# A change to a kernel

A Trainium2 kernel in Tile. Each change is traced through the code before it is run; then its result is given, and at the end why.

## The inputs

From the reference program:

~~~python
D_MODEL = 4096
BATCH = 1
SEQ = 256
DEPTH = 2
N_MEM = 256
REC_WIDTH = 3 * D_MODEL // 4
XA_HEADS = 4
XA_HEAD_DIM = D_MODEL // (4 * XA_HEADS)
XA_WIDTH = XA_HEADS * XA_HEAD_DIM
IN_WIDTH = 2 * REC_WIDTH + 2 * XA_WIDTH
MIX_WIDTH = REC_WIDTH + XA_WIDTH
S5_GROUP = 16
S5_GROUPS = REC_WIDTH // S5_GROUP
S5_STATE = 64
S5_DT_MIN = 1e-3
S5_DT_MAX = 1e-1
LRU_BLOCK = 256
LRU_BLOCKS = REC_WIDTH // LRU_BLOCK
LRU_C = 8.0
CONV_W = 4
N_MIXERS = 2
N_A = (DEPTH + 1) // 2
N_B = DEPTH // 2
EPS = 1e-6
kernel_name = 'hybrid_s5_rglru_memxattn_sandwich'
~~~

The reference program's inputs, by name, type and shape:

~~~text
x: float32 [1, 256, 4096]
mem: float32 [1, 256, 4096]
w_in: float32 [2, 4096, 8192]
w_kv: float32 [2, 4096, 2048]
w_out: float32 [2, 4096, 4096]
pre_norm: float32 [2, 4096]
post_norm: float32 [2, 4096]
mem_norm: float32 [2, 4096]
s5_lam_re: float32 [1, 192, 64]
s5_lam_im: float32 [1, 192, 64]
s5_log_step: float32 [1, 192]
s5_b_re: float32 [1, 192, 64, 16]
s5_b_im: float32 [1, 192, 64, 16]
s5_c_re: float32 [1, 192, 16, 64]
s5_c_im: float32 [1, 192, 16, 64]
s5_d: float32 [1, 3072]
s5_w_glu: float32 [1, 3072, 3072]
s5_b_glu: float32 [1, 3072]
lru_conv_w: float32 [1, 4, 3072]
lru_conv_b: float32 [1, 3072]
lru_w_a: float32 [1, 12, 256, 256]
lru_b_a: float32 [1, 12, 256]
lru_w_x: float32 [1, 12, 256, 256]
lru_b_x: float32 [1, 12, 256]
lru_lam: float32 [1, 3072]
~~~

## The kernel

This version passes the check below. Parts that the changes do not touch are left out, as marked.

~~~python
from collections import deque
from contextlib import ExitStack
import numpy as np
import concourse.bass as bass
import concourse.tile as tile
from concourse import mybir
from concourse._compat import with_exitstack
from concourse.masks import make_identity
F32 = mybir.dt.float32
F32R = mybir.dt.float32r
I32 = mybir.dt.int32
AF = mybir.ActivationFunctionType
ALU = mybir.AluOpType
PSUM = bass.MemoryType.PSUM
DRAM = bass.MemoryType.DRAM
D = 4096
T = 256
E = 3072
XA = 1024
EPS = 1e-6
KD = D // 128
# ... lines 22 to 29 stand in the diff
for _n, _w in (("pre", 2 * KD), ("post", 2 * KD), ("memg", 2 * KD), ("d", KE), ("bglu", KE),
               ("cw", 4 * KE), ("cb", KE), ("ba", KE), ("bx", KE), ("lam", KE)):
    SM[_n] = (_o, _w)
    _o += _w
SM_W = _o
SHAPE = {"n8": (8, 1), "n2": (2, 4), "n4": (4, 2), "w2": (2, 4), "v": (4, 2)}
# ... lines 36 to 44 stand in the diff
        n *= s
    return n
class Trunk:
    def __init__(self, ctx, tc, I, out):
        self.tc, self.nc, self.I, self.out = tc, tc.nc, I, out
        self.ctx = ctx
        self.pe_t = self.dve_t = self.act_t = 0.0
        self.pieces = deque()
        self.due = {}
        self.hooks = {}
        self.step = -6
        self.side = deque()
        self.steps = []
        self.done = set()
        self.fine = False
        self.late = 0
        self.pen = 120
    def _dve(self, c, n=512):
        self.dve_t += c
        if n <= 128 and self.pen:
            if self.pieces:
                self.fill()
            else:
                self.dve_t += self.pen
    def tt(self, out, a, b, op):
        self._dve(1.04 * size(out) + 70, size(out))
        self.nc.vector.tensor_tensor(out=out, in0=a, in1=b, op=op)
    def add(self, out, a, b):
        self.tt(out, a, b, ALU.add)
    def sub(self, out, a, b):
        self.tt(out, a, b, ALU.subtract)
    def mul(self, out, a, b):
        self.tt(out, a, b, ALU.mult)
    def stt(self, out, a, s, b, op0, op1):
        self._dve(1.04 * size(out) + 130, size(out))
        self.nc.vector.scalar_tensor_tensor(out=out, in0=a, scalar=s, in1=b, op0=op0, op1=op1)
    def ts(self, out, a, s1, op0, s2=None, op1=None):
        self._dve(0.55 * size(out) + 70, size(out))
        if op1 is None:
            self.nc.vector.tensor_scalar(out=out, in0=a, scalar1=s1, scalar2=None, op0=op0)
        else:
            self.nc.vector.tensor_scalar(out=out, in0=a, scalar1=s1, scalar2=s2, op0=op0, op1=op1)
# ... lines 87 to 95 left out
    def acopy(self, out, a):
        self.act_t += 0.86 * size(out) + 110
        self.nc.scalar.copy(out=out, in_=a)
    def mm(self, out, lhsT, rhs, start, stop, cost):
        self.pe_t += cost
        self.nc.tensor.matmul(out, lhsT=lhsT, rhs=rhs, start=start, stop=stop)
    def dma(self, out, in_):
        out, in_ = (a.bitcast(F32) if a.dtype == F32R else a for a in (out, in_))
        self.nc.sync.dma_start(out=out, in_=in_)
    def fill(self):
        if self.pieces:
            self.pieces.popleft()()
    def at(self, k, fn):
        self.due.setdefault(max(k, self.step + self.late), deque()).append(fn)
    def hook(self, i, fn):
        self.hooks.setdefault(i, []).append(fn)
    def setup(self):
        tc, ctx = self.tc, self.ctx
        P = lambda name, bufs, **kw: ctx.enter_context(tc.tile_pool(name=name, bufs=bufs, **kw))
        self.cpool = P("const", 1)
        self.wraw = P("wraw", 3)
        self.whi = P("whi", 6)
        self.wlo = P("wlo", 6)
        self.big = P("big", 1)
        self.ev = P("ev", 3)
        self.stp = P("st", 2)
        self.ps_acc = P("psacc", 4, space=PSUM)
        self.ps_x = P("psx", 3, space=PSUM)
        self.ps_m = P("psm", 1, space=PSUM)
        self.pm = self.ps_m.tile([128, 2, T], F32, name="pm")
        self.dram = P("dram", 1, space=DRAM)
# ... lines 127 to 135 stand in the diff
        self.h1 = dt("h1", [KD, 128, T])
        self.qd = [dt(f"qd{i}", [KX, 128, T]) for i in range(2)]
        self.sq = [dt(f"sqd{i}", [KX, 128, T]) for i in range(2)]
        self.kd = [dt(f"kd{i}", [KX, 128, T]) for i in range(2)]
        self.vd = [dt(f"vd{i}", [2, 128, XA]) for i in range(2)]
        c = self.cpool
        self.sm = c.tile([128, SM_W], F32, name="sm")
        self.ones = c.tile([128, 128], F32, name="ones")
        self.ident = c.tile([128, 128], F32, name="ident")
        self.n4sp = c.tile([128, KE], F32, name="n4sp")
        self.acc = c.tile([128, 2, T], F32, name="acc")
        self.rbx = c.tile([128, T], F32, name="rbx")
        self.rbm = c.tile([128, T], F32, name="rbm")
        self.colm = c.tile([128, 2], F32, name="colm")
        self.nc.vector.memset(self.ones, 1.0)
        make_identity(self.nc, self.ident)
# ... lines 152 to 154 left out
    def acc_square(self, src, first):
        sq = self.stp.tile([128, 2, T], F32, name="sq", tag="sq", bufs=1)
        self.act(sq, src, AF.Square)
        if first:
            self.vcopy(self.acc, sq)
        else:
            self.add(self.acc, self.acc, sq)
    def rstd(self, rb, col, when, then=None):
        nc = self.nc
        st = {}
        def s0():
            ps = self.pm[:, 0, :]
# ... lines 167 to 201 left out
    def prep(self, src, gain, layer, dst, ks, square=False, last=False, rb=None, col=None):
        st = self.stp.tile([128, 2, T], F32, name="st", tag="st")
# ... lines 204 to 215 left out
    def prep_phase(self, start, src, gain, layer, dst, square=False, rb=None, col=None, spacing=1):
        def load(c):
            if c >= KD // 2:
                return
            f = self.prep(src, gain, layer, dst(), (2 * c, 2 * c + 1), square, c == KD // 2 - 1, rb, col)
            def go():
                f()
                load(c + 2)
            self.hook(start + int(c * spacing), go)
        self.hook(start - 3, lambda: load(0))
        self.hook(start - 2, lambda: load(1))
    def add_phase(self, name, operand, evac, ks=None, whole=False, ready=lambda kg: True):
        idx = 0
        first = True
        w = self.I["w_" + name]
        for m0, nm, form in FORMS[name]:
            mc, kc = SHAPE[form]
            kk = ks or list(range(KD))
            nkg = len(kk) // kc
            for mg in range(nm // mc):
                grp = {}
                for kg in range(nkg):
                    self.steps.append(dict(w=w, idx=idx, m=m0 + mg * mc, kg=kg, nkg=nkg, grp=grp, mc=mc, kc=kc,
                                           ks=kk[kg * kc:kg * kc + kc], operand=operand, evac=evac, form=form,
                                           whole=whole,
                                           ready=(lambda kg=kg: ready(kg)) if first else (lambda: True)))
                    idx += 1
                first = False
# ... lines 244 to 269 left out
    def mm_step(self, i):
# ... lines 271 to 275 left out
        X = s["operand"]()
        grp, mc, kc, form = s["grp"], s["mc"], s["kc"], s["form"]
        wide = form == "w2"
        if s["kg"] == 0:
            n = 2 if form == "v" else mc if wide else mc // 2
            grp["acc"] = [self.ps_acc.tile([128, 2, T], F32, name="acc", tag="acc") for _ in range(n)]
        acc = grp["acc"]
# ... lines 283 to 324 left out
            def add(m):
                self.add(t[:, m, :], t[:, m, :], acc[m][:, 0, :])
# ... lines 327 to 344 left out
    def run_side(self):
        while self.side and self.dve_t < self.pe_t and self.act_t < self.pe_t:
            self.late = 1
            try:
                if next(self.side[0]) == "wait":
# ... lines 350 to 354 left out
    def run(self):
        n = len(self.steps)
        i = -5
        while i < n or self.due or self.side:
            self.step += 1
            for f in self.hooks.pop(i, ()):
                f()
            q = self.due.pop(self.step, None)
            while q:
                q.popleft()()
                self.fill()
                if not q:
                    q = self.due.pop(self.step, None)
            if not 0 <= i < n or self.steps[i]["ready"]():
# ... lines 369 to 372 left out
                w = i + 4
            else:
                self.pe_t += 2616
                w = -1
            self.dve_t = max(self.dve_t, self.pe_t - 2200)
            self.act_t = max(self.act_t, self.pe_t - 2200)
            self.run_side()
            while self.pieces:
                self.fill()
            self.load_w(w)
    def e(self, tag, dt=F32):
# ... lines 384 to 391 stand in the diff
        self.at(self.step + 2, c)
    def ev_silu(self, dst):
        def f(m, ps):
            g, sg = self.e("e1"), self.e("e2")
            o = self.ev.tile([128, T], F32, name="e3", tag="e3", bufs=2)
            self.mul(g, ps, self.rbx)
            self.act(sg, g, AF.Sigmoid)
            self.at(self.step + 1, lambda: self.mul(o, g, sg))
            self.at(self.step + 2, lambda: self.dma(dst[m], o))
        return f
    def ev_row(self, dst, rb):
        def f(m, ps):
            o = self.e("e1")
            self.mul(o, ps, rb)
            self.at(self.step + 2, lambda: self.dma(dst[m], o))
        return f
    def ev_v(self, dst, tag="sq"):
        def f(half, n, ps):
            o = self.stp.tile([128, 2, T], F32, name=tag, tag=tag, bufs=1 if tag == "sq" else 2).rearrange("p a b -> p (a b)")
            self.act(o, ps, AF.Identity, scale=self.colm[:, n:n + 1])
            self.dma(dst[n, :, half * 512:half * 512 + 512], o)
        return f
    def put_mixed(self, X, k, y):
        self.acopy(X[:, 0, k, :], y)
        self.at(self.step + 1, lambda: self.sub(X[:, 1, k, :], y, X[:, 0, k, :].bitcast(F32)))
    def ev_glu(self, m, ps):
        st = self.stp.tile([128, 2, T], F32, name="st", tag="st")
        self.dma(st[:, 0, :], self.gF[m])
        self.dma(st[:, 1, :], self.sil[m])
        sg, y = self.e("e1"), self.e("e2")
        self.act(sg, ps, AF.Sigmoid, bias=self.small("bglu", m))
# ... lines 423 to 428 left out
        ps = accs[i]
# ... lines 430 to 465 left out
    def boundary(self):
        self.B = self.big.tile([128, 2, KD, T], F32R, name="Bhn", tag="B")
        rb = self.rbx.unsqueeze(1).to_broadcast([128, 2, T])
        for c in range(KD // 2):
            r = {}
            def f0(c=c, r=r):
                o = self.bdl.pop(c)
                h = self.bd.tile([128, 2, T], F32, name="bh", tag="bh", bufs=4)
                r["h"] = h
                self.mul(h, o, rb)
                self.nc.gpsimd.dma_start(out=h, in_=self.I["x"][2 * c:2 * c + 2].rearrange("k p t -> p k t"),
                                         accum_op=ALU.add)
                self.boundary_load(c + 2)
            def f1(c=c, r=r):
                for j in range(2):
                    k = 2 * c + j
                    self.act(self.B[:, 0, k, :], r["h"][:, j, :], AF.Identity, scale=self.small("pre", KD + k))
                r["sq"] = self.bd.tile([128, 2, T], F32, name="bs", tag="bs", bufs=1)
                self.act(r["sq"], r["h"], AF.Square)
            def f2(c=c, r=r):
                h = r["h"]
                for j in range(2):
                    k = 2 * c + j
                    self.stt(self.B[:, 1, k, :], h[:, j, :], self.small("pre", KD + k),
                             self.B[:, 0, k, :].bitcast(F32), ALU.mult, ALU.subtract)
                if c == 0:
                    self.vcopy(self.acc, r["sq"])
                else:
                    self.add(self.acc, self.acc, r["sq"])
                for j in range(2):
# ... lines 496 to 502 stand in the diff
    def set_rb(self):
        self.rbx = self.rbx2
        self.bdctx.close()
        self.lru_begin()
    def ev_g1(self, m, ps):
        st = self.stp.tile([128, 2, T], F32, name="st", tag="st")
        self.dma(st[:, 0, :], self.hs[m])
        g, sg = self.e("e1"), self.e("e2")
        self.mul(g, ps, self.rbx)
        self.act(sg, g, AF.Sigmoid)
        def b():
            self.mul(g, g, sg)
            self.mul(g, g, st[:, 0, :])
            self.put_mixed(self.A, m, g)
        self.at(self.step + 1, b)
    def ev_out1(self, m, accs, i):
        if m == 0:
            self.fin = self.big.tile([128, 2, KD, T], F32, name="Bfin", tag="B")
        def out(k, ps, g):
            self.act(self.fin[:, 0, k, :], ps, AF.Identity, scale=g)
            self.dma(self.fin[:, 1, k, :], self.h1[k])
        self.ev_out(1, m, accs, i, out, lambda: self.rstd(None, self.colm2, self.step, then=self.final))
    def final(self):
        k0 = 0
        for c, n in enumerate((4, 4, 4, 4, 4, 4, 4, 2, 2)):
            k = slice(k0, k0 + n)
            k0 += n
            rb = self.pm[:, 0, :].unsqueeze(1).to_broadcast([128, n, T])
# ... lines 531 to 571 left out
    def sincos_gen(self, s, c, th, t):
# ... lines 573 to 595 left out
        self.ts(m1, q, 0.5, ALU.mult, 0.25, ALU.subtract)
# ... lines 597 to 600 left out
        self.stt(c, z, -0.5, c, ALU.mult, ALU.add)
        yield
        self.ts(m1, m1, MAGIC, ALU.subtract)
        self.ts(c, c, 1.0, ALU.add)
        self.stt(m1, m1, -2.0, q, ALU.mult, ALU.add)
        self.ts(m2, m1, -1.0, ALU.mult, 1.0, ALU.add)
# ... lines 607 to 614 left out
        yield
        self.ts(m1, q, 1.5, ALU.is_ge)
        self.ts(z, q, 0.5, ALU.is_ge)
        self.ts(m1, m1, -2.0, ALU.mult, 1.0, ALU.add)
        self.sub(z, z, m2)
        self.mul(s, k, m1)
        self.ts(z, z, -2.0, ALU.mult, 1.0, ALU.add)
        self.mul(c, r, z)
        yield
    def s5(self):
        I, at = self.I, self.at
# ... lines 626 to 645 stand in the diff
        yield "wait"
        self.ts(lr, lr, -1e-4, ALU.min)
        yield from self.exp_gen(dt, th, tmp[0:4] + [ki])
        self.mul(th, li, dt)
        self.mul(t0, lr, dt)
        yield from self.exp_gen(t1, t0, tmp[0:4] + [ki])
# ... lines 652 to 664 stand in the diff
        self.mul(kr, t0, den)
        yield
        self.mul(t0, ai, lr)
        self.mul(t1, nr, li)
# ... lines 669 to 856 stand in the diff
    def s5_a_b(self, region, t0, n):
        tt = slice(t0, t0 + n)
# ... lines 859 to 883 stand in the diff
        else:
            self._dve(130)
    def attention(self, layer, X):
        es = ExitStack()
        ap = es.enter_context(self.tc.tile_pool(name=f"att{layer}", bufs=2))
        L = {}
        def load(h):
            if h >= 4:
                return
            q = ap.tile([128, 2, T], F32, name="q", tag="q")
            k = ap.tile([128, 2, T], F32, name="k", tag="k")
            v = ap.tile([128, 2, T], F32, name="v", tag="v")
            s = ap.tile([128, 2, T], F32, name="s", tag="s")
            for j in range(2):
                self.dma(q[:, j], self.qd[layer][2 * h + j])
                self.dma(k[:, j], self.kd[layer][2 * h + j])
                self.dma(s[:, j], self.sq[layer][2 * h + j])
                self.dma(v[:, j], self.vd[layer][j, :, h * 256:h * 256 + 256])
            L[h] = (q, k, v, s)
        load(0)
        for _ in range(3):
            yield "wait"
        for h in range(4):
            load(h + 1)
            q, k, v, s = L.pop(h)
            ps = self.ps_x.tile([128, 2, T], F32, name="pss", tag="x")
            for l in range(2):
                for j in range(2):
                    self.mm(ps[:, l, :], q[:, j, l * 128:l * 128 + 128], k[:, j, :], j == 0, j == 1, 432)
            yield "wait"
            p = ap.tile([128, 2, T], F32, name="p", tag="p", bufs=1)
# ... lines 915 to 924 left out
            yield "wait"
# ... lines 926 to 928 left out
            yield "wait"
            yield "wait"
# ... lines 931 to 937 left out
            yield "wait"
            self.acopy(pT, pst)
            yield "wait"
            yield "wait"
# ... lines 942 to 945 left out
            yield "wait"
# ... lines 947 to 949 left out
            yield "wait"
# ... lines 951 to 981 left out
    def lru_block(self, b, G):
        lp, at = self.lp, self.at
        L = self.lru[b] = {}
        cw = lambda t, m: self.small("cw", t * KE + m)
        def load():
# ... lines 987 to 989 left out
        def c0():
# ... lines 991 to 1013 left out
        def g1():
# ... lines 1015 to 1046 left out
    def gate_step(self, s):
        L = self.lru[s["idx"]]
        hi, lo = s["hi"], s["lo"]
        ps = [self.ps_x.tile([128, 2, T], F32, name="psg", tag="x") for _ in range(2)]
        L["ps"] = ps
        for g in range(2):
            for m in range(2):
                for k in range(2):
# ... lines 1055 to 1058 left out
                    self.mm(o, wh, xh, k == 0, False, 109)
                    self.mm(o, wh, xl, False, False, 109)
                    self.mm(o, wl, xh, False, k == 1, 109)
        del s["hi"], s["lo"]
        for k, f in L["post"]:
            self.at(self.step + k, f)
    def build(self):
        I, nc = self.I, self.nc
        self.setup()
        c = self.cpool
        self.colm2 = c.tile([128, 2], F32, name="colm2")
        self.rbx2 = c.tile([128, T], F32, name="rbx2")
        self.dma(self.sm, I["small"])
        self.act(self.colm2, self.ones[:, 0:2])
        self.A = self.big.tile([128, 2, KD, T], F32R, name="A", tag="A")
        A, B = (lambda: self.A), (lambda: self.B)
        self.lru = {}
        mark = {}
        self.add_phase("u0", A, self.ev_u0)
        self.add_phase("g0", A, self.ev_silu(self.sil))
        self.add_phase("gq0", A, self.ev_silu(self.sq[0]))
        self.add_phase("q0", A, lambda m, ps: self.ev_row(self.qd[0], self.rbx)(m, ps))
# ... lines 1081 to 1095 stand in the diff
        def ev_u1(m, ps):
            late.append((m, ps))
            if len(late) == 1:
                self.at(self.step, turn)
        def turn():
            if self.rbx is self.rbx2:
                self.ev_row(self.uF, self.rbx)(*late.popleft())
            if late:
                self.at(self.step + 1, turn)
        self.add_phase("u1", B, ev_u1)
        self.add_phase("gq1", B, self.ev_silu(self.sq[1]))
        self.add_phase("q1", B, lambda m, ps: self.ev_row(self.qd[1], self.rbx)(m, ps))
        mark["gate1"] = len(self.steps)
        self.add_phase("g1", B, self.ev_g1)
        gates = [mark["u1"] + 46 + 13 * b for b in range(12)]
        for b in range(12):
            self.steps.insert(gates[b], dict(w=I["w_lru"], idx=b, custom=self.gate_step, ready=lambda: True))
            self.hook(gates[b] - 12, lambda b=b: self.lru_block(b, self.step + 12))
        mark["out1"] = len(self.steps)
        self.add_phase("out1", A, self.ev_out1, ks=list(range(KE, KD)) + list(range(KE)), whole=True,
# ... lines 1116 to 1137 stand in the diff
            start_B()
            while ("v", 0) not in self.done:
                yield "wait"
            yield from self.attention(0, B)
        self.side.append(self.s5())
        self.side.append(att0())
# ... lines 1144 to 1150 stand in the diff
        self.hook(gates[-1] + 12, att1_begin)
        for p in ("out0", "out1"):
            self.hook(mark[p] + 40, lambda: self.act(self.colm2, self.ones[:, 0:2], AF.Sqrt))
        self.mark = mark
        self.run()
@with_exitstack
def kernel_body(ctx: ExitStack, tc: tile.TileContext, I: dict, out: bass.AP):
    with tc.manual_schedule():
        Trunk(ctx, tc, I, out).build()
def lay(w, mc=4, kc=2):
    K, M = w.shape
    a = w.reshape(K // 128 // kc, kc, 128, M // 128 // mc, mc, 128).transpose(3, 0, 2, 1, 4, 5)
    return np.ascontiguousarray(a).reshape(-1, 128, kc * mc * 128)
def cols(v):
    return np.ascontiguousarray(v.reshape(-1, 128).T)
def layout(i):
    A = {k: np.asarray(v) for k, v in i.items()}
    r = {}
    r["x"] = np.ascontiguousarray(A["x"][0].T).reshape(KD, 128, T)
    r["mem"] = np.ascontiguousarray(A["mem"][0].T).reshape(KD, 128, T)
    W = {"glu": A["s5_w_glu"][0]}
    for l in range(2):
        w, kv, o = A["w_in"][l], A["w_kv"][l], A["w_out"][l]
        W[f"u{l}"], W[f"g{l}"] = w[:, :E], w[:, E:2 * E]
        W[f"q{l}"], W[f"gq{l}"] = w[:, 2 * E:2 * E + XA], w[:, 2 * E + XA:]
        W[f"k{l}"], W[f"v{l}"] = kv[:, :XA], kv[:, XA:]
        W[f"out{l}"] = np.concatenate([o[E:], o[:E]], axis=0)
    for n, w in W.items():
        r["w_" + n] = np.concatenate([lay(w[:, m * 128:(m + c) * 128], *SHAPE[f]) for m, c, f in FORMS[n]])
    ga = np.stack([A["lru_w_a"][0], A["lru_w_x"][0]], axis=1)
    ga = ga.reshape(12, 2, 2, 128, 2, 128).transpose(0, 3, 1, 2, 4, 5)
    r["w_lru"] = np.ascontiguousarray(ga).reshape(12, 128, 1024)
    parts = {"pre": cols(A["pre_norm"]), "post": cols(A["post_norm"]), "memg": cols(A["mem_norm"]),
             "d": cols(A["s5_d"]), "bglu": cols(A["s5_b_glu"]), "cw": cols(A["lru_conv_w"]),
             "cb": cols(A["lru_conv_b"]), "ba": cols(A["lru_b_a"]), "bx": cols(A["lru_b_x"]),
             "lam": cols(A["lru_lam"])}
    r["small"] = np.concatenate([parts[n] for n in SM], axis=1)
    pl = lambda v: v.reshape(NT, 128).T
# ... lines 1189 to 1209 stand in the diff
    nc = _bacc.Bacc("TRN2", target_bir_lowering=False, num_devices=1)
    I = {}
    for name, a in arrays.items():
        I[name] = nc.dram_tensor(f"in_{name}", a.shape, mybir.dt.from_np(a.dtype), kind="ExternalInput").ap()
    out = nc.dram_tensor("out_0", (KD, 128, T), F32, kind="ExternalOutput").ap()
    with tile.TileContext(nc) as tc:
        kernel_body(tc, I, out)
    return nc
def kernel(**inputs):
    from concourse.bass_utils import run_bass_kernel_spmd as _run
    arrays = layout(inputs)
    nc = build_nc(arrays)
    r = _run(nc, [{f"in_{k}": v for k, v in arrays.items()}], core_ids=[0])
    o = np.asarray(r.results[0]["out_0"])
    return np.ascontiguousarray(o.reshape(D, T).T).reshape(1, T, D)
~~~

## The check

Each version is built for the chip and then run in the instruction-level simulator with its race detector on. The run must end, and the outputs must be finite and agree with the reference within bounds. A version can fail by a data race, a semaphore race, a deadlock, NaN or inf, wrong values, a read of memory that it has not written, or a refusal by the build. The simulator fills memory that was never written with NaN and refuses most reads of bytes that still belong to an earlier tile. Tile gives a tile its slot at its first write; tiles of one tag take their slots in the order in which the code first writes them, while other ready work may be reordered; a deadlock over slots is found when the kernel is built. The race detector takes semaphore waits and drains, with what follows from them, as order. Queue order serves between TensorE's matmuls and transposes, except in the row-tile case below; on another engine it does not order a compute instruction's write after an earlier compute instruction's read, whatever the distance. It also counts as data races, when nothing orders them, two engines on one PSUM bank and 32-partition quadrant, reads included; two matmuls from different row tiles of one tiling mode into one bank and quadrant; and two Pool instructions in which different Q7 cores both read or both write the same 16 partitions, the cores being counted from each operand's start partition. A wait on an engine's compute instruction covers its earlier compute instructions. Most reads of SBUF or PSUM bytes last written under another tensor's name are refused, padding included.

## Change 1, to the kernel above

~~~diff
--- before.py
+++ after.py
@@ -22,8 +22,8 @@
 KE = E // 128
 KX = XA // 128
 NT = 96
-BT = 48
-TH = T // 2
+L4 = 4
+TQ = T // L4
 MAGIC = 12582912.0
 SM = {}
 _o = 0
@@ -36,9 +36,9 @@
 def blocks(nm, form=None, n=0):
     return ([(0, n, form)] if form else []) + [(n, nm - n, "w2")]
 FORMS = {"u0": [(0, 8, "n8"), (8, 4, "n2"), (12, KE - 12, "w2")], "g0": blocks(KE), "gq0": blocks(KX), "q0": blocks(KX),
-         "k0": blocks(KX, "n4", 4), "v0": [(0, KX, "v")], "k1": blocks(KX, "n4", 4),
+         "k0": blocks(KX, "n4", 4), "v0": [(0, KX, "v")], "k1": blocks(KX),
          "glu": blocks(KE, "n4", 4), "out0": blocks(KD), "v1": [(0, KX, "v")],
-         "u1": blocks(KE, "n4", 8), "gq1": blocks(KX), "q1": blocks(KX), "g1": blocks(KE), "out1": blocks(KD)}
+         "u1": blocks(KE), "gq1": blocks(KX), "q1": blocks(KX), "g1": blocks(KE), "out1": blocks(KD)}
 def size(ap):
     n = 1
     for s in ap.shape[1:]:
@@ -127,9 +127,8 @@
         dt = lambda n, s, d=F32: self.dram.tile(s, d, name=n, tag=n)
         self.uF = dt("uF", [KE, 128, T])
         self.aD = dt("aD", [NT, 2, 2, 64])
-        self.bD = dt("bD", [128, KE, 2, 128])
+        self.bD = dt("bD", [3, 128, KE, 2, 64])
         self.gF = dt("gF", [KE, 128, T])
-        self.gHL = dt("gHL", [2, KE, 128, T])
         self.sil = dt("sil", [KE, 128, T])
         self.hs = dt("hs", [KE, 128, T])
         self.og = dt("og", [KD, 128, T])
@@ -384,8 +383,8 @@
         return self.ev.tile([128, T], dt, name=tag, tag=tag)
     def ev_u0(self, m, ps):
         u = self.e("e1")
-        v = lambda t: t.rearrange("p (t e) -> p e t", e=2)
-        self.mul(u.rearrange("p (e t) -> p e t", e=2), v(ps), v(self.rbx))
+        v = lambda t: t.rearrange("p (t e) -> p e t", e=L4)
+        self.mul(u.rearrange("p (e t) -> p e t", e=L4), v(ps), v(self.rbx))
         def c():
             self.dma(self.uF[m], u)
             self.done.add(("u", m))
@@ -496,7 +495,7 @@
                     self.dma(self.h1[2 * c + j], h[:, j, :])
                 if c == KD // 2 - 1:
                     self.rstd(self.rbx2, self.colm2, self.step + 1, then=self.set_rb)
-            w = self.step + 1 + 2 * c
+            w = self.step + 1 + 5 * c // 2
             self.at(w, f0)
             self.at(w + 2, f1)
             self.at(w + 3, f2)
@@ -626,20 +625,21 @@
         es = ExitStack()
         sp = es.enter_context(self.tc.tile_pool(name="s5", bufs=2))
         X0 = self.big.tile([128, 16384], F32, name="Bs5", tag="B")
-        XN = BT * 2 * (TH + 1)
-        X = X0[:, 0:XN].rearrange("p (n c t) -> p n c t", n=BT, c=2)
+        XN = NT * 2 * (TQ + 1)
+        X = X0[:, 0:XN].rearrange("p (n c t) -> p n c t", n=NT, c=2)
         tail = lambda o, n: X0[:, XN + o:XN + o + n]
-        cf = sp.tile([128, 6 * NT], F32, name="cf", bufs=1)
-        ar, ai, kr, nki, k2r, nk2i = (cf[:, i * NT:(i + 1) * NT] for i in range(6))
-        A2 = sp.tile([128, NT, 2, 2], F32, name="A2", bufs=1)
+        cf = sp.tile([128, 10 * NT], F32, name="cf", bufs=1)
+        col = lambda i: cf[:, i * NT:(i + 1) * NT]
+        ar, ai = col(0), col(1)
+        kc = [(col(2 + 2 * i), col(3 + 2 * i)) for i in range(L4)]
+        kr, nki = kc[0]
+        aux = sp.tile([128, 768], F32, name="aux", bufs=1)
+        A4 = aux[:, 0:4 * NT].rearrange("p (n a b) -> p n a b", a=2, b=2)
+        m = aux[:, 4 * NT:8 * NT].rearrange("p (n a b) -> p n a b", a=2, b=2)
         sc = [X0[:, i * NT:(i + 1) * NT] for i in range(20)]
         lr, li, dt, th, den, nr, t0, t1 = sc[0:8]
         tmp = sc[8:15]
         ki = sc[15].bitcast(I32)
-        z = X0[:, 4096:4096 + 6144]
-        self.nc.gpsimd.memset(z, 0.0)
-        at(20, lambda: self.dma(self.bD[:, 0:12], z.rearrange("p (t k q) -> p t k q", k=2, q=128)[:, 0:12]))
-        at(22, lambda: self.dma(self.bD[:, 12:], z.rearrange("p (t k q) -> p t k q", k=2, q=128)[:, 12:]))
         self.dma(X0[:, 0:2 * NT].rearrange("p (c n) -> p c n", c=2), I["s5l"][:, 0:2, :])
         self.dma(th, I["s5l"][:, 2, :])
         yield "wait"
@@ -652,13 +652,21 @@
         yield from self.sincos_gen(ai, ar, th, tmp[0:6])
         self.mul(ai, ai, t1)
         self.mul(ar, ar, t1)
+        asb = X0[:, 2048:2304].rearrange("p (k q) -> p k q", k=2)
+        ps = self.ps_x.tile([128, 2, T], F32, name="psa", tag="x")
+        for k in range(2):
+            self.pe_t += 214
+            self.nc.tensor.transpose(ps[:, k, 0:128], cf[:, 128 * k:128 * k + 128], self.ident)
         self.ts(nr, ar, -1.0, ALU.add)
         yield
+        self.acopy(asb, ps[:, :, 0:128])
         self.mul(den, lr, lr)
         self.mul(t0, li, li)
         self.add(den, den, t0)
         self.recip(den, den)
         yield
+        for k, n, rows in ((0, 0, asb[0:NT, 0]), (1, 0, asb[NT:128, 0]), (1, 128 - NT, asb[0:2 * NT - 128, 1])):
+            self.dma(self.aD[n:n + rows.shape[0], :, k], rows.rearrange("n (g q) -> n g q", g=2))
         self.mul(t0, nr, lr)
         self.mul(t1, ai, li)
         self.add(t0, t0, t1)
@@ -669,188 +677,167 @@
         self.sub(t0, t1, t0)
         self.mul(nki, t0, den)
         yield
-        self.mul(t0, kr, ar)
-        self.mul(t1, nki, ai)
-        self.add(k2r, t0, t1)
-        self.mul(t0, nki, ar)
-        self.mul(t1, kr, ai)
-        self.sub(nk2i, t0, t1)
-        yield
+        for (pr, pi), (qr, qi) in zip(kc, kc[1:]):
+            self.mul(t0, pr, ar)
+            self.mul(t1, pi, ai)
+            self.add(qr, t0, t1)
+            self.mul(t0, pi, ar)
+            self.mul(t1, pr, ai)
+            self.sub(qi, t0, t1)
+            yield
         self.mul(t0, ar, ar)
         self.mul(t1, ai, ai)
-        self.sub(A2[:, :, 0, 0], t0, t1)
-        self.sub(A2[:, :, 1, 1], t0, t1)
-        yield
+        self.sub(nr, t0, t1)
         self.mul(t0, ar, ai)
-        self.ts(A2[:, :, 0, 1], t0, 2.0, ALU.mult)
-        self.ts(A2[:, :, 1, 0], t0, -2.0, ALU.mult)
-        d0s = [sp.tile([128, 128], F32, name=f"d0{i}", tag=f"d0{i}", bufs=1) for i in range(2)]
-        W = [sp.tile([128, 1024], F32, name=f"W{i}", tag=f"W{i}", bufs=1) for i in range(2)] + [tail(2560, 1024)]
-        W = [w.rearrange("p (i j c q) -> p i j c q", i=2, j=2, c=2) for w in W]
-        for t in d0s + W:
+        self.ts(den, t0, 2.0, ALU.mult)
+        yield
+        self.mul(t0, nr, nr)
+        self.mul(t1, den, den)
+        self.sub(A4[:, :, 0, 0], t0, t1)
+        self.sub(A4[:, :, 1, 1], t0, t1)
+        yield
+        self.mul(t0, nr, den)
+        self.ts(A4[:, :, 0, 1], t0, 2.0, ALU.mult)
+        self.ts(A4[:, :, 1, 0], t0, -2.0, ALU.mult)
+        W = [sp.tile([128, 1024], F32, name="W0", bufs=1), tail(0, 1024), tail(1024, 1024)]
+        for t in W:
             self.nc.gpsimd.memset(t, 0.0)
         yield
-        asb = X0[:, 12288:12544].rearrange("p (k q) -> p k q", k=2)
-        ps = self.ps_x.tile([128, 2, T], F32, name="psa", tag="x")
-        for k in range(2):
-            self.pe_t += 214
-            self.nc.tensor.transpose(ps[:, k, 0:128], cf[:, 128 * k:128 * k + 128], self.ident)
-        self.acopy(asb, ps[:, :, 0:128])
-        yield "wait"
-        for k, n, rows in ((0, 0, asb[0:NT, 0]), (1, 0, asb[NT:128, 0]), (1, 128 - NT, asb[0:2 * NT - 128, 1])):
-            self.dma(self.aD[n:n + rows.shape[0], :, k], rows.rearrange("n (g q) -> n g q", g=2))
-        yield "wait"
-        for f in self.s5_a_b(X0[:, 4096:], 0, KE // 2):
-            yield f() if f else "wait"
+        for h in range(2):
+            for f in self.s5_a_b(X0[:, 4096:], h * KE // 2, KE // 2):
+                yield f() if f else "wait"
         for _ in range(3):
             yield "wait"
-        self.ab = deque(self.s5_a_b(tail(0, 3072), 12, 6) + self.s5_a_b(tail(0, 3072), 18, 6))
         self.nc.gpsimd.memset(X[:, :, :, 0:1], 0.0)
         st = {}
+        wv = [w.rearrange("p (i k q) -> p i k q", i=4, k=2) for w in W]
+        us = [tail(2048 + 256 * i, 256) for i in range(4)]
         def x_load(ct, w, u):
-            u = u.rearrange("p (i t) -> p i t", i=2)
-            src = self.uF[ct].rearrange("(i j c) (e t) -> j e c i t", i=2, j=2, e=2)
-            for e, b in enumerate((self.bD, I["s5b"])):
-                bv = b.rearrange("(i j c) t k q -> j t c i k q", i=2, j=2)
-                for j in range(2):
-                    r = slice(64 * j + 32 * e, 64 * j + 32 * e + 32)
-                    self.dma(w[r, :, j], bv[j, ct])
-                    self.dma(u[r], src[j, e])
+            u = u.rearrange("p (i t) -> p i t", i=4)
+            src = self.uF[ct].rearrange("(i c) (e t) -> e c i t", i=4, e=L4)
+            for e in range(L4):
+                b = I["s5bc"] if e == L4 - 1 else self.bD[e]
+                bv = b.rearrange("(i g c) t k q -> t g k c i q", i=4, g=2)
+                for g in range(2):
+                    r = slice(32 * e + 16 * g, 32 * e + 16 * g + 16)
+                    for k in range(2):
+                        self.dma(w[r, :, k, 64 * g:64 * g + 64], bv[ct, g, k])
+                self.dma(u[32 * e:32 * e + 32], src[e])
             st["x", ct] = (w, u, self.step)
-        def x_mm(blk, ct):
+        def x_mm(ct):
             w, u, _ = st.pop(("x", ct))
-            for i in range(2):
-                ps = self.ps_x.tile([128, 2, 2, TH], F32, name="psx", tag="x")
-                for j in range(2):
-                    for c in range(2):
-                        self.mm(ps[:, j, c, :], w[:, i, j, c, :], u[:, i, :], True, True, 218)
-                n = 4 * ct - blk * BT + 2 * i
-                self.acopy(X[:, n:n + 2, :, 1:], ps)
-        v4 = lambda t: t.rearrange("p (c j m) -> p c j m", c=2, j=4)
+            ps = self.ps_x.tile([128, 4, 2, TQ], F32, name="psx", tag="x")
+            for i in range(4):
+                for k in range(2):
+                    self.mm(ps[:, i, k, :], w[:, i, k, :], u[:, i, :], True, True, 224)
+            self.acopy(X[:, 4 * ct:4 * ct + 4, :, 1:], ps)
+        v4 = lambda t, j=4: t.rearrange("p (c j m) -> p c j m", c=2, j=j)
+        Cb = [W[0], sp.tile([128, 1024], F32, name="C1", bufs=1)]
+        Cs = [c.rearrange("p (s k j m) -> p s k j m", s=L4, k=2, j=4) for c in Cb]
+        D = [aux[:, 384 * i:384 * i + 384].rearrange("p (s m) -> p s m", s=3) for i in range(2)]
         def y_load(ct, part):
             s = st.setdefault(ct, {})
             if part == 0:
-                s["craw"] = v4(tail(1536 + 256 * (ct % 2), 256))
+                s["craw"] = v4(tail(1536 + 128 * (ct % 2), 128))
                 self.dma(s["craw"], I["s5c"][ct])
             elif part == 1:
-                s["b2"] = v4(tail(2048 + 256 * (ct % 2), 256))
+                s["b2"] = v4(tail(1792 + 256 * (ct % 2), 256))
                 self.dma(s["b2"], I["s5b2"][ct])
             else:
                 s["u"] = sp.tile([128, T], F32, name="u", tag="u")
                 self.dma(s["u"], self.uF[ct])
         def y_coef(ct):
             s = st[ct]
-            P = v4(tail(3584, 256))
-            Q = v4(sp.tile([128, 256], F32, name="cQ", tag="cQ", bufs=1))
+            P, Q = v4(tail(2304, 128)), v4(tail(2432, 128))
             g = self.nc.gpsimd
-            for i, (re, im) in enumerate(((kr, nki), (k2r, nk2i))):
-                C = v4(tail(2560 + 512 * (ct % 2) + 256 * i, 256))
-                b = lambda v: v[:, 4 * ct:4 * ct + 4].unsqueeze(1).unsqueeze(3).to_broadcast([128, 2, 4, 32])
+            for i, (re, im) in enumerate(kc):
+                C = Cs[ct % 2][:, i]
+                b = lambda v: v[:, 4 * ct:4 * ct + 4].unsqueeze(1).unsqueeze(3).to_broadcast([128, 2, 4, 16])
                 g.tensor_tensor(out=P, in0=s["craw"], in1=b(re), op=ALU.mult)
                 g.tensor_tensor(out=Q, in0=s["craw"], in1=b(im), op=ALU.mult)
-                g.tensor_tensor(out=C[:, 0], in0=P[:, 0], in1=Q[:, 1], op=ALU.add)
-                g.tensor_tensor(out=C[:, 1], in0=Q[:, 0], in1=P[:, 1], op=ALU.subtract)
-                s["C", i] = C
-        def d0_mm(ct):
+                for h in range(2):
+                    r, c = slice(64 * h, 64 * h + 64), slice(16 * h, 16 * h + 16)
+                    g.tensor_tensor(out=C[r, 0, :, c], in0=P[r, 0], in1=Q[r, 1], op=ALU.add)
+                    g.tensor_tensor(out=C[r, 1, :, c], in0=Q[r, 0], in1=P[r, 1], op=ALU.subtract)
+        def d_mm(ct):
             s = st[ct]
-            d = self.pm[:, 0, 0:32]
+            s["d"] = self.ps_x.tile([128, 3, 32], F32, name="psd", tag="x")
             for k in range(2):
                 for j in range(4):
-                    self.mm(d[32 * j:32 * j + 32], s["b2"][:, k, j, :], s["C", 0][:, k, j, :], k == 0, k == 1, 66)
-        def d0_copy(ct):
-            d = d0s[ct % 2]
+                    self.mm(s["d"][32 * j:32 * j + 32], s["b2"][:, k, j, :], Cs[ct % 2][:, 0:3, k, j, :],
+                            k == 0, k == 1, 66)
+        def d_copy(ct):
+            d = D[ct % 2]
             for j in range(4):
                 r = slice(32 * j, 32 * j + 32)
-                self.acopy(d[r, r], self.pm[r, 0, 0:32])
-        def y_mm(blk, ct):
+                self.acopy(d[r, :, r], st[ct]["d"][r])
+        def y_mm(ct):
             s = st[ct]
-            c = ct - blk * (BT // 4)
-            ps = self.pm[:, 1, :].rearrange("p (e t) -> p e t", e=2)
+            ps = self.pm[:, 1, :].rearrange("p (e t) -> p e t", e=L4)
             s["y"] = ps
-            self.done.add(("ym", ct))
-            ue = s["u"][:, 0:TH]
-            self.mm(ps[:, 0, :], d0s[ct % 2], ue, True, False, 218)
-            for e in range(2):
+            C, d, u = Cs[ct % 2], D[ct % 2], s["u"].rearrange("p (e t) -> p e t", e=L4)
+            for i in range(3):
+                self.mm(ps[:, i:3, :], d[:, i, :], u[:, 0:3 - i, :], i == 0, False, 330 - 53 * i)
+            for e in range(L4):
+                o = e == L4 - 1
                 for k in range(2):
                     for j in range(4):
-                        self.mm(ps[32 * j:32 * j + 32, e, :], s["C", 1 - e][:, k, j, :],
-                                X[:, c * 4 + j, k, e:e + TH], e == 1 and k == 0, k == 1, 74)
-        def y_tasks(blk, ct, S):
+                        self.mm(ps[32 * j:32 * j + 32, e, :], C[:, 0 if o else e + 1, k, j, :],
+                                X[:, ct * 4 + j, k, o:o + TQ], o and k == 0, e > 1 and k == 1, 60)
+        def y_tasks(ct, S):
             s = st.setdefault(ct, {})
             y = tail(256 * (ct % 4), 256)
             w = tail(1024 + 256 * (ct % 2), 256)
-            r = {}
             def f3():
-                self.stt(y.rearrange("p (t e) -> p e t", e=2), s["u"].rearrange("p (e t) -> p e t", e=2),
+                self.stt(y.rearrange("p (t e) -> p e t", e=L4), s["u"].rearrange("p (e t) -> p e t", e=L4),
                          self.small("d", ct), s["y"], ALU.mult, ALU.add)
             def f4():
                 self.act(w, y, AF.Square)
                 self.act(w, w, AF.Identity, scale=0.044715, bias=self.ones[:, 0:1])
             def f8():
-                r["h"] = sp.tile([128, T], F32R, name="gh", tag="gh", bufs=1)
-                self.acopy(r["h"], y)
-            def f9():
-                gl = sp.tile([128, T], F32R, name="gl", tag="gl", bufs=1)
-                self.sub(gl, y, r["h"].bitcast(F32))
                 self.dma(self.gF[ct], y)
-                self.dma(self.gHL[0, ct], r["h"])
-                self.dma(self.gHL[1, ct], gl)
                 self.done.add(("g", ct))
                 del st[ct]
-            at(S - 5, lambda: y_load(ct, 0))
-            at(S - 4, lambda: y_load(ct, 1))
-            at(S - 2, lambda: y_coef(ct))
+            at(S - 6, lambda: y_load(ct, 0))
+            at(S - 5, lambda: y_load(ct, 1))
+            at(S - 4, lambda: y_coef(ct))
             at(S, lambda: y_load(ct, 2))
-            at(S, lambda: d0_mm(ct))
-            at(S + 1, lambda: d0_copy(ct))
-            at(S + 2, lambda: y_mm(blk, ct))
+            at(S, lambda: d_mm(ct))
+            at(S + 1, lambda: d_copy(ct))
+            at(S + 2, lambda: y_mm(ct))
             at(S + 3, f3)
             at(S + 4, f4)
             at(S + 5, lambda: self.mul(w, w, y))
             at(S + 6, lambda: self.act(w, w, AF.Sigmoid, scale=1.5957691216057308))
             at(S + 7, lambda: self.mul(y, y, w))
             at(S + 8, f8)
-            at(S + 9, f9)
-        for blk in range(NT // BT):
-            n = BT // 4
-            ws = W[:2] if blk else W
-            us = [self.acc[:, i] for i in range(2)] if blk else [tail(1536 + 256 * i, 256) for i in range(4)]
-            a = z = 0
-            while z < n:
-                ct = blk * n + a
-                if a < n and a < z + len(ws) and ("u", ct) in self.done:
-                    x_load(ct, ws[a % len(ws)], us[a % len(us)])
-                    a += 1
-                ct = blk * n + z
-                if a > z and st["x", ct][2] <= self.step - 3 and (blk == 0 or ("ym", ct - n) in self.done):
-                    x_mm(blk, ct)
-                    z += 1
-                yield "wait"
-            self.done.add(("seq", blk))
-            self.fine = True
-            self.pen = 20
-            c0 = blk * (BT // 4)
-            for t in range(1, TH):
-                m = sp.tile([128, BT, 2, 2], F32, name="m", tag="m")
-                sb = X[:, :, :, t:t + 1].to_broadcast([128, BT, 2, 2])
-                self.mul(m, A2[:, blk * BT:blk * BT + BT], sb)
-                self.seqfill()
-                xt = X[:, :, :, t + 1]
-                self.add(xt, xt, m[:, :, 0, :])
-                self.seqfill()
-                self.add(xt, xt, m[:, :, 1, :])
-                self.seqfill()
-                if t % 5 == 0 and self.ab:
-                    f = self.ab.popleft()
-                    if f:
-                        f()
-                yield
-            self.fine = False
-            self.pen = 120
-            self.done.add(("y", blk))
-            S = self.step + 6
-            for c in range(BT // 4):
-                y_tasks(blk, c0 + c, S + 5 * c // 2)
+        a = z = 0
+        while z < KE:
+            if a < KE and a < z + 3 and ("u", a) in self.done:
+                x_load(a, wv[a % 3], us[a % 4])
+                a += 1
+            if a > z and st["x", z][2] <= self.step - 3:
+                x_mm(z)
+                z += 1
+            yield "wait"
+        for c in Cb:
+            self.nc.gpsimd.memset(c, 0.0)
+        self.pen = 20
+        for t in range(1, TQ):
+            sb = X[:, :, :, t:t + 1].to_broadcast([128, NT, 2, 2])
+            self.mul(m, A4, sb)
+            self.seqfill()
+            xt = X[:, :, :, t + 1]
+            self.add(xt, xt, m[:, :, 0, :])
+            self.seqfill()
+            self.add(xt, xt, m[:, :, 1, :])
+            self.seqfill()
+            yield
+        self.pen = 120
+        self.nc.gpsimd.memset(aux, 0.0)
+        S = self.step + 7
+        for ct in range(KE):
+            y_tasks(ct, S + 3 * ct)
         while ("g", KE - 1) not in self.done:
             yield "wait"
         es.close()
@@ -859,25 +846,26 @@
         A, B, P, Q = (region[:, 128 * n * i:128 * n * i + 128 * n].rearrange("p (t k q) -> p t k q", k=2, q=64)
                       for i in range(4))
         a5 = self.aD.rearrange("(t j) g k q -> j g t (k q)", j=4)
-        b5 = self.bD.rearrange("(j g c) t k (h q) -> j g h c t k q", j=4, g=2, h=2)
-        rows = [(j, g, slice(32 * j + 16 * g, 32 * j + 16 * g + 16)) for j in range(4) for g in range(2)]
         half = [slice(0, n // 2), slice(n // 2, n)]
         bc = lambda k, h: A[:, h, k].unsqueeze(2).to_broadcast([128, n // 2, 2, 64])
         def load():
             self.dma(B, self.I["s5bc"][:, tt])
-            for j, g, r in rows:
-                self.dma(A[r].rearrange("p t k q -> p t (k q)"),
-                         a5[j, g, tt].unsqueeze(0).to_broadcast([16, n, 128]))
-        def add(h):
-            self.sub(P[:, h, 0], P[:, h, 0], Q[:, h, 1])
-            self.fill()
-            self.add(P[:, h, 1], P[:, h, 1], Q[:, h, 0])
-        def store():
-            for j, g, r in rows:
-                self.dma(b5[j, g, g, :, tt], P[r])
-        work = [f for h in half for f in (lambda h=h: self.mul(P[:, h], B[:, h], bc(0, h)),
-                                          lambda h=h: self.mul(Q[:, h], B[:, h], bc(1, h)), lambda h=h: add(h))]
-        return [load, None, None, None] + work + [store]
+            for j in range(4):
+                for g in range(2):
+                    r = slice(32 * j + 16 * g, 32 * j + 16 * g + 16)
+                    self.dma(A[r].rearrange("p t k q -> p t (k q)"),
+                             a5[j, g, tt].unsqueeze(0).to_broadcast([16, n, 128]))
+        work = [load, None, None, None]
+        for i, (x, y) in enumerate(((B, P), (P, B), (B, P))):
+            def add(h, y=y):
+                self.sub(y[:, h, 0], y[:, h, 0], Q[:, h, 1])
+                self.fill()
+                self.add(y[:, h, 1], y[:, h, 1], Q[:, h, 0])
+            for h in half:
+                work += [lambda h=h, x=x: self.mul(Q[:, h], x[:, h], bc(1, h)),
+                         lambda h=h, x=x, y=y: self.mul(y[:, h], x[:, h], bc(0, h)), lambda h=h, add=add: add(h)]
+            work.append(lambda i=i, y=y: self.dma(self.bD[2 - i][:, tt], y))
+        return work
     def seqfill(self):
         if self.pieces:
             self.fill()
@@ -1081,15 +1069,13 @@
         mark["k0"] = len(self.steps)
         self.add_phase("k0", A, self.ev_row(self.kd[0], self.rbm))
         self.add_phase("v0", A, self.ev_v(self.vd[0]))
-        mark["k1"] = len(self.steps)
-        self.add_phase("k1", A, self.ev_row(self.kd[1], self.rbm))
         mark["glu"] = len(self.steps)
         self.add_phase("glu", A, self.ev_glu, ks=list(range(KE)),
                        ready=lambda kg: ("gload", 2 * kg + 1) in self.done)
         mark["out0"] = len(self.steps)
         self.add_phase("out0", B, self.ev_out0, ks=list(range(KE, KD)) + list(range(KE)), whole=True,
                        ready=lambda kg: ("att", 0) in self.done)
-        mark["v1"] = len(self.steps)
+        self.add_phase("k1", A, self.ev_row(self.kd[1], self.rbm))
         self.add_phase("v1", A, self.ev_v(self.vd[1], "st"))
         mark["u1"] = len(self.steps)
         late = deque()
@@ -1116,22 +1102,23 @@
                        ready=lambda kg: ("att", 1) in self.done)
         self.prep_phase(-1, I["x"], "pre", 0, A, True, self.rbx, self.colm2, spacing=1.5)
         self.prep_phase(mark["k0"] - 6, I["mem"], "memg", 0, A, True, self.rbm, self.colm)
-        self.prep_phase(mark["k1"] - 14, I["mem"], "memg", 1, A)
-        def load_g(k):
-            if ("gload", k) in self.done:
-                return
-            self.done.add(("gload", k))
-            for s in range(2):
-                self.dma(self.A[:, s, k, :], self.gHL[s, k])
-        def try_g(k):
-            if ("gload", k) in self.done:
-                return
-            if ("g", k) in self.done:
-                load_g(k)
-            else:
-                self.at(self.step + 1, lambda: try_g(k))
-        for k in range(KE):
-            self.hook(mark["glu"] - 8 + k // 4 + 2, lambda k=k: try_g(k))
+        gl = deque()
+        def g_turn(nl=0, ns=0):
+            if nl < KE // 2 and nl < ns + 2 and ("g", 2 * nl + 1) in self.done:
+                st = self.stp.tile([128, 2, T], F32, name="st", tag="st")
+                self.dma(st, self.gF[2 * nl:2 * nl + 2].rearrange("k p t -> p k t"))
+                gl.append((st, self.step))
+                nl += 1
+            if gl and gl[0][1] <= self.step - 2:
+                st, _ = gl.popleft()
+                k = slice(2 * ns, 2 * ns + 2)
+                self.acopy(self.A[:, 0, k, :], st)
+                self.sub(self.A[:, 1, k, :], st, self.A[:, 0, k, :].bitcast(F32))
+                self.done.add(("gload", 2 * ns + 1))
+                ns += 1
+            if ns < KE // 2:
+                self.at(self.step + 1, lambda: g_turn(nl, ns))
+        self.hook(mark["glu"] - 14, g_turn)
         def start_B():
             self.B = self.big.tile([128, 2, KD, T], F32R, name="Bmix", tag="B")
         def att0():
@@ -1144,7 +1131,7 @@
         def mem1():
             self.prep_phase(mark["out0"] + 8, I["mem"], "memg", 1, A, spacing=2)
         self.hook(mark["out0"] + 4, mem1)
-        self.hook(mark["k1"] + 8, lambda: self.done.add(("v", 0)))
+        self.hook(mark["glu"] + 6, lambda: self.done.add(("v", 0)))
         def att1_begin():
             self.lpctx.close()
             self.side.append(self.attention(1, A))
@@ -1189,21 +1176,18 @@
     ls = np.repeat(A["s5_log_step"][0][:, None], 64, axis=1)
     r["s5l"] = np.ascontiguousarray(np.stack([pl(A["s5_lam_re"][0]), pl(A["s5_lam_im"][0]), pl(ls)], axis=1))
     f = np.float32
-    b = np.zeros((4, 2, 16, 24, 2, 2, 64), f)
-    c = np.zeros((24, 2, 64, 2, 4, 2, 16), f)
+    c = np.zeros((24, 2, 64, 2, 4, 16), f)
     b2 = np.zeros((24, 2, 64, 2, 4, 2, 16), f)
     for k, (bn, cn) in enumerate((("s5_b_re", "s5_c_re"), ("s5_b_im", "s5_c_im"))):
         bv = A[bn][0].reshape(24, 4, 2, 64, 16)
         cv = A[cn][0].reshape(24, 4, 2, 16, 64)
         for g in range(2):
-            b[:, g, :, :, k, g, :] = bv[:, :, g].transpose(1, 3, 0, 2)
             b2[:, g, :, k, :, g, :] = bv[:, :, g].transpose(0, 2, 1, 3)
-            c[:, g, :, k, :, g, :] = cv[:, :, g].transpose(0, 3, 1, 2)
-    r["s5b"] = b.reshape(128, 24, 2, 128)
+            c[:, g, :, k] = cv[:, :, g].transpose(0, 3, 1, 2)
     r["s5bc"] = np.ascontiguousarray(np.stack([A[n][0].reshape(24, 4, 2, 64, 16).transpose(1, 2, 4, 0, 3).reshape(128, 24, 64)
                                                for n in ("s5_b_re", "s5_b_im")], axis=2))
     r["s5b2"] = b2.reshape(24, 128, 2, 4, 32)
-    r["s5c"] = c.reshape(24, 128, 2, 4, 32)
+    r["s5c"] = c.reshape(24, 128, 2, 4, 16)
     return r
 def build_nc(arrays):
     import concourse.bacc as _bacc
~~~

### Trace

1. The main hunks, in order.
 - Constants: `BT`/`TH` become `L4 = 4`, `TQ = 64`.
 - `FORMS`: `k1` and `u1` become all "w2".
 - DRAM: `bD` becomes `[3,128,KE,2,64]`, and `gHL` goes.
 - `ev_u0` splits time by 4. The boundary spacing becomes `5*c//2`.
 - `s5` setup: `cf` is 10*NT wide, `aux` is 768 wide, the `z` memset goes, and the `psa` transposes with `asb` and the `aD` stores move up.
 - Powers `kc` and `A4`, three W buffers, new `x_load`/`x_mm`, `y_coef` on half partitions, `d_mm`/`d_copy`, `y_mm`, and one 63-step scan.
 - `s5_a_b` makes three powers.
 - `k1` moves after `out0`. `g_turn` replaces the `gHL` loads. Host array `s5c` changes and `s5b` goes.

2. `ev_u0`: 256 columns are viewed as (t e) with e=4, giving [128,4,64] on both sides. Column 64e+t holds time 4t+e. Shapes agree for `ps`, `rbx` and `u`.

3. Space inside X0: `XN = 96*2*65 = 12480`, leaving 16384-12480 = 3904. During x the tail uses W at 0..2048 and `us` at 2048..3072. During y it uses y at 0..1024, w to 1536, craw to 1792, b2 to 2304, and P,Q to 2560. All fit. The `s5_a_b` region runs 4096 to 4096+4*128*12 = 10240, below 12480. `asb` at 2048..2304 is clear of the `sc` slots, which end at 1920. Nothing overlaps.

4. Are the moved transposes fed by written data? The lines are `cf[:, 128 * k:128 * k + 128]` for k=0,1.
 - Column map of `cf`: `ar` 0..95, `ai` 96..191, `kr` 192..287, `nki` 288..383.
 - k=0 reads columns 0..127: `ar` whole and `ai` 0..31.
 - k=1 reads 128..255: `ai` 32..95 (columns 128..191) and `kr` 0..63 (columns 192..255).

5. Who writes columns 192..255 before this? The printed order is: load of lr, li, th; `ts(lr...)`; `exp_gen(dt, th, tmp...)`; products into th and t0; `exp_gen(t1, t0, ...)`; `sincos_gen(ai, ar, th, tmp[0:6])`; then `mul(ai, ai, t1)` and `mul(ar, ar, t1)`. Only `ar` and `ai` lie in `cf`. `lr`..`t1`, `tmp` and `ki` are slices of X0. The first write to `kr` is `self.mul(kr, t0, den)`, after `recip(den, den)` and two more yields. There is no memset of `cf`.

6. Could a dependency delay the transpose until `kr` is written? The write of `kr` stands later in program order, so it is a write after this read. Tile holds that write behind the transpose, not the reverse. Before the diff the same transposes stood after `kr`, `nki` and `k2r` were computed, so all 256 columns had been written. The move takes that away. The k=1 transpose reads 64 columns on 128 partitions that no instruction has filled.

7. Are the bytes used? `aD` takes `asb[0:96,0]`, `asb[96:128,0]` and `asb[0:64,1]`; rows 64..127 of k=1 are dropped. The numbers for A are therefore right, and output rows 64..127 never reach DRAM. The instruction still reads the unwritten bytes, and `acopy(asb, ps[:, :, 0:128])` carries the result on. The check names such a read as a way to fail, and likely fails it whether or not its result is used.

8. `x_load`: w is [128, i=4, k=2, q=128]. Row 32e+16g takes q 64g..64g+63, source [16,4,64], destination [16,4,64]. The off-diagonal part stays zero from the memset. `bD[2-i]` holds A^(i+1)B, so e=0 gets A^3 B and e=3 gets `s5bc`. With `A4` = A^4 this is the step-4 recurrence. For ct=0, 12 and 23, `X[:, 4*ct:4*ct+4]` ends at 96. Values agree.

9. `x_mm`: the PSUM tile is 4*2*64*4 B = 2048 B, one bank. Eight separate starts clear only bits and nothing accumulates across them, so earlier data stays, as the Trainium skill's PSUM page states.

10. `y_mm`: the i=0 matmul starts columns e=0..2, and i=1 and i=2 add. The e=3 group starts per quadrant (`o and k == 0`) and clears the bank's bits. Do e=0..2 still need theirs? Their last matmuls come before e=3. At e=3, j=0..3 touch separate quadrants, and k=1 then adds. That closes. `pm[:, 0]` in the same bank keeps its data.

11. `y_coef` on Pool: P and Q are written over 128 partitions, then the h=1 adds start at partition 64, so core 0 touches partitions 64..79, which core 4 wrote. The GPSIMD page requires a semaphore wait there. The add truly depends on P and Q, so Tile generates one. The next i rewrites P after those reads, again a tracked dependency. The memset of C is earlier on the queue than the mult that the add waits for, and a wait on an engine's compute instruction covers its earlier compute instructions. It closes.

12. `D` in `aux`: `memset(aux)` follows the last scan read of `A4` and `m`. `d_copy` writes the diagonal [32,3,32] blocks, and `y_mm` reads full [128,128] blocks, zero elsewhere. `Cb[0]` is W0 under the same tile; `C1` is fully memset before `y_coef`. Both are written first.

13. `g_turn`: it loads pairs when `("g", 2nl+1)` is done, 12 pairs, two in flight against tag "st" with 2 slots. `ev_glu` shares the tag. It takes its `st` tiles in code order after the glu `ready` condition, which needs `gload` of the last pair consumed by that step. No circular wait appears in the printed lines; the loop between is left out.

14. Weighing: steps 8 to 13 close. The read in steps 4 to 7 happens on every schedule and early, before any scan. The escape is a simulator that lets the NaN fill pass through to rows nobody uses; the same fact might otherwise be named NaN on the way. The forecast is a refusal of the k=1 transpose, which reads `cf` columns 192..255 before `kr` exists.

Verdict before the run: it reads memory that it has not written, or goes out of bounds (chance of passing: 14 in 100).

### Result

The version produced NaN or inf.

~~~text
NonfiniteError: psa_1560 has 8192 nan elements, 25%
~~~

## Trying a fix

Steps 4 to 7 found it. The message's 8192 NaN elements of `psa` are the 64 output rows that the k=1 transpose makes from `cf` columns 192..255, times 128 columns. The 25% is their share of the 32768 elements in `ps[:, :, 0:128]`, which `acopy` reads. Those columns need finite contents first.

~~~diff
--- before.py
+++ after.py
@@ -634,4 +634,5 @@
         kc = [(col(2 + 2 * i), col(3 + 2 * i)) for i in range(L4)]
         kr, nki = kc[0]
+        self.nc.gpsimd.memset(kr, 0.0)
         aux = sp.tile([128, 768], F32, name="aux", bufs=1)
         A4 = aux[:, 0:4 * NT].rearrange("p (n a b) -> p n a b", a=2, b=2)
~~~

`kr` is columns 192..287 of `cf`, so the memset fills all 64 columns the early transpose lacked, and output rows 64..127 of k=1 become zeros that `aD` never takes. The transpose depends on the memset, and the later `mul(kr, t0, den)` replaces the zeros, behind the transpose's read. No space is added. The remaining risk is a fault that the first one hid, in the new Pool coefficient work, the scan or the left-out lines. Chance of passing: 77 in 100.

The patched version passed the check.

The run confirms that finite contents in `cf` columns 192..255 suffice; the version was not run on a chip. It does not confirm that the NaN was caught at `acopy`, since the message names no instruction. The patch fills the columns before the read and keeps the early transposes. As no output takes the dropped rows, it changes no result and only quiets the check. It adds one Pool memset, which the k=1 transpose must now follow, and the dropped rows are still transposed and copied. The memset fills 96 columns where 64 were needed.

## Why change 1 failed

The rule is the check's NaN fill of memory that was never written: a read takes in the whole slice, dropped rows included. Before the change the transposes stood after `kr`, `nki` and `k2r` had been computed, and that position alone protected the read, for nothing clears `cf`.

Only the checker objects: the `aD` stores take `asb[0:2 * NT - 128, 1]`, rows 0..63, and each transposed row depends on its own column alone. A chip would carry stale bytes into rows that nothing uses (not run).

The trace in hindsight. The forecast was right about the cause, not about the form: it expected a refusal, and the run reported NaN. Steps 4 to 7 decided it. Step 14 is false in "a refusal of the k=1 transpose": the read went through and NaN turned up in `psa`, which the step names only as the other way the fact might be reported. Step 5 is false in "two more yields": after `self.recip(den, den)` one yield stands before `self.mul(kr, t0, den)`. Step 8 is false in "For ct=0, 12 and 23": the slice ends at 4, 52 and 96, so only ct=23 reaches 96; all three lie within X. Step 13 leaves out the loop between and rests partly on left-out lines. The patched version keeps the lines of steps 8 to 13, so its pass settles those doubts for the check.

To carry over. When an instruction is moved earlier, recount the full slice it reads against the writes that now precede it. A slice sized to a round 128 may run past the named columns into a neighbour that is written later, even where the extra rows are dropped.
